# A change to a kernel

A Trainium2 kernel in Tile. Each change is traced through the code before it is run; then its result is given, and at the end why.

## The inputs

From the reference program:

~~~python
D_MODEL = 1024
BATCH = 1
SEQ = 512
DEPTH = 1
D_INNER = 2 * D_MODEL
D_ATTN = D_INNER // 2
D_SSM = D_INNER - D_ATTN
SB_HEAD_DIM = 64
SB_HEADS = D_ATTN // SB_HEAD_DIM
SSM_HEAD_DIM = 64
SSM_HEADS = D_SSM // SSM_HEAD_DIM
SSM_GROUPS = 2
SSM_STATE = 128
CONV_WIDTH = 4
SSD_CHUNK = 128
Q_BLOCK = 128
NORM_EPS = 1e-6
D_XBC = D_SSM + 2 * SSM_GROUPS * SSM_STATE
D_PROJ = 4 * D_ATTN + D_XBC + SSM_HEADS + D_SSM
DT_MIN = 1e-3
DT_MAX = 1e-1
CHUNK = 64
RET_HEADS = 4
RET_QK_DIM = 256
RET_V_DIM = 256
RET_QK = RET_HEADS * RET_QK_DIM
RET_V = RET_HEADS * RET_V_DIM
POOL_WINDOWS = (2, 4, 8, 16)
POOL_GROUPS = 4
POOL_GROUP_DIM = 256
POOL_WIDTH = POOL_GROUPS * POOL_GROUP_DIM
N_BRANCH = 2
IN_WIDTH = 2 * RET_QK + 2 * RET_V + POOL_WIDTH + N_BRANCH * D_MODEL
D_FF = 2816
ROPE_BASE = 10000.0
FFN_RES_WEIGHT = 0.5
_drawn_inputs = setup_inputs
def setup_inputs(seed=0):
    out = dict(first_inputs(seed))
    for name, value in second_inputs(seed + 1).items():
        if name != "x":
            out[name + "_2"] = value
    return out
def setup_inputs(seed=0):
    import zlib
    import numpy as np
    out = dict(_drawn_inputs(seed))
    spreads = {}
    factors = {'conv_b': 6.617,
     'd_skip': 3.422,
     'norm_ffn1_2': 5.904,
     'norm_mix_2': 3.879,
     'gate_bias_2': 8.0,
     'pool_scale_2': 19.307,
     'norm_ffn2_2': 34.146,
     'norm_final_2': 24.101}
    for name, (base, spread) in spreads.items():
        noise = np.random.default_rng([zlib.crc32(name.encode()), seed]).standard_normal(out[name].shape)
        drawn = base * np.exp(spread * noise) if base else spread * noise
        out[name] = jnp.asarray(drawn.astype(out[name].dtype))
    for name, factor in factors.items():
        out[name] = (out[name] * factor).astype(out[name].dtype)
    return out
~~~

## The kernel

This version passes the check below.

~~~python
import math
from collections import deque
from contextlib import ExitStack
import numpy as np
import concourse.bass as bass
import concourse.tile as tile
from concourse import mybir
F32 = mybir.dt.float32
F32R = mybir.dt.float32r
AF = mybir.ActivationFunctionType
ALU = mybir.AluOpType
PSUM = bass.MemoryType.PSUM
DRAM = bass.MemoryType.DRAM
P = 128
S = 512
D = 1024
KD = D // P
EPS = 1e-6
NEG = -1.0e30
FF = 2816
NF = FF // P
FH = NF // 2
ZC = (0, 346, 692, 1040)
SLOTS = (55, 16, 4)
WARM = (10, 18, 8, 5)
VEC = {}
def _vec_layout():
    n = 0
    for name, w in (
        ("gin", 8), ("bsh", 8), ("bsc", 8), ("bgt", 8), ("cw0", 12), ("cw1", 12), ("cw2", 12),
        ("cw3", 12), ("cb", 12), ("sbg", 8), ("ssg", 8), ("gf", 8), ("g1", 8), ("gm", 8), ("gb0", 8),
        ("gb1", 8), ("ps", 8), ("g2", 8), ("gfin", 8), ("dtb", 16), ("alog", 16), ("dsk", 16),
    ):
        VEC[name] = (n, w)
        n += w
    return n
NVEC = _vec_layout()
def program(tc, A, out, dump=None):
    nc = tc.nc
    PE, ACT, DVE, POOL, SP = nc.tensor, nc.scalar, nc.vector, nc.gpsimd, nc.sync
    es = ExitStack()
    cst = es.enter_context(tc.tile_pool(name="cst", bufs=1))
    sml = es.enter_context(tc.tile_pool(name="sml", bufs=2))
    act = es.enter_context(tc.tile_pool(name="act", bufs=A["_slots"][0]))
    wk = es.enter_context(tc.tile_pool(name="wk", bufs=A["_slots"][1]))
    wr = es.enter_context(tc.tile_pool(name="wr", bufs=4))
    wh = es.enter_context(tc.tile_pool(name="wh", bufs=3))
    wl = es.enter_context(tc.tile_pool(name="wl", bufs=3))
    pp = es.enter_context(tc.tile_pool(name="pp", bufs=8, space=PSUM))
    dr = es.enter_context(tc.tile_pool(name="dr", bufs=1, space=DRAM))
    es.enter_context(tc.manual_schedule(engines={mybir.EngineType.PE}))
    uid = [0]
    def nm(s):
        uid[0] += 1
        return f"{s}_{uid[0]}"
    def a(dt=F32, name="a", shape=(P, S)):
        return act.tile(list(shape), dt, tag="a", name=nm(name))
    def k_(dt=F32, name="k", shape=(P, S)):
        return wk.tile(list(shape), dt, tag="k", name=nm(name))
    def tbl(shape=(P, S)):
        return sml.tile(list(shape), F32, tag="tb", name=nm("tb"), bufs=A["_slots"][2])
    def small(shape, name, dt=F32, bufs=2):
        return sml.tile(list(shape), dt, tag=name, name=nm(name), bufs=bufs)
    def const(shape, name, dt=F32):
        return cst.tile(list(shape), dt, tag=name, name=name)
    def ps_(name="ps"):
        return pp.tile([P, S], F32, tag="p", name=nm(name))
    def after(later, earlier):
        tc.add_manual_dep(
            later.ins, earlier.ins.name,
            mybir.DependencyInfo(mybir.DependencyClass.Sync, mybir.DependencyReason.DATA), reason="order of loads")
    def mm(o, l, r, start, stop):
        PE.matmul(o, l, r, start=start, stop=stop)
    def mm3(o, w, x, start, stop):
        mm(o, w[0], x[0], start, False)
        mm(o, w[0], x[1], False, False)
        mm(o, w[1], x[0], False, stop)
    def cp(o, i, scale=None):
        if scale is None:
            ACT.copy(o, i)
        else:
            ACT.activation(o, i, AF.Copy, scale=scale)
    def lo(l, src, h, scale=None):
        if scale is None:
            return DVE.tensor_sub(l, src, h.bitcast(F32))
        return DVE.scalar_tensor_tensor(l, src, scale, h.bitcast(F32), op0=ALU.mult, op1=ALU.subtract)
    def split_into(h, l, src, scale=None):
        cp(h, src, scale)
        return lo(l, src, h, scale)
    def split(src, scale=None, name="s"):
        h, l = a(F32R, name + "h"), a(F32R, name + "l")
        split_into(h, l, src, scale)
        return h, l
    def wload(ap, n, dep=None, order=None):
        r = wr.tile([P, 1024], F32, tag="wr", name=nm("wr"))
        d = SP.dma_start(r[:, :n], ap)
        if dep is not None:
            after(d, dep)
        h = wh.tile([P, 1024], F32R, tag="wh", name=nm("wh"))
        l = wl.tile([P, 1024], F32R, tag="wl", name=nm("wl"))
        i = ACT.copy(h[:, :n], r[:, :n])
        j = DVE.tensor_sub(l[:, :n], r[:, :n], h[:, :n].bitcast(F32))
        if order is not None:
            after(i, order[0])
            after(j, order[1])
        return h, l
    class Stream:
        def __init__(self, ap, units):
            self.ap, self.units, self.i, self.cur = ap, units, 0, None
        def next(self):
            c, o = divmod(self.i, 8)
            if o == 0:
                n = 128 * min(8, self.units - self.i)
                self.cur = wload(self.ap[c, :, :n], n)
            self.i += 1
            return tuple(t[:, o * 128 : o * 128 + 128] for t in self.cur)
    queue = deque()
    def adv(n=10**9):
        while n > 0 and queue:
            try:
                n -= next(queue[0])
            except StopIteration:
                queue.popleft()
    def drain(job):
        while job in queue:
            adv(1)
    def put(job):
        queue.append(job)
        return job
    def proj(stream, xs, fin):
        ps = ps_("mp")
        for k, x in enumerate(xs):
            mm3(ps, stream.next(), x, k == 0, k == len(xs) - 1)
            yield 1
        fin(ps)
    def modeb(aps, n, xs, fin, side=None):
        pss = [ps_("mb") for _ in range(4)]
        for kk, ap in enumerate(aps):
            w = wload(ap, 2 * n)
            if side is not None:
                side(kk)
            for t in range(4):
                for k2 in range(2):
                    k = 2 * kk + k2
                    xh, xl = (x[:, t * P : (t + 1) * P] for x in xs[k])
                    h, l = (u[:, k2 * n : (k2 + 1) * n] for u in w)
                    o = pss[t][:, :n]
                    mm(o, xh, h, k == 0, False)
                    mm(o, xh, l, False, False)
                    mm(o, xl, h, False, k == KD - 1)
                if kk == len(aps) - 1:
                    fin(t, pss[t])
                yield 2
    crow = const([1, D], "crow")
    SP.dma_start(crow, A["c"])
    vec = const([P, NVEC], "vec")
    SP.dma_start(vec, A["vec"])
    cm = const([P, 320], "cm")
    SP.dma_start(cm, A["cm"])
    ident, triu = cm[:, 0:128], cm[:, 128:256]
    def V(name, j=None, w=1):
        b, n = VEC[name]
        return vec[:, b : b + n] if j is None else vec[:, b + j : b + j + w]
    ones = const([P, P], "ones")
    POOL.memset(ones, 1.0)
    mhalf = const([P, 4], "mhalf")
    POOL.memset(mhalf, -0.5)
    zcol = const([P, 1], "zcol")
    POOL.memset(zcol, 0.0)
    def colsum(sq, more=None, cols=range(4), pc=None):
        if pc is None:
            pc = ps_("pc")
        for j in cols:
            ts = [sq[:, j * P : (j + 1) * P]]
            if more is not None:
                ts.append(more[:, (j - cols[0]) * P : (j - cols[0] + 1) * P])
            for n, t in enumerate(ts):
                mm(pc[:, j : j + 1], t, ones[:, 0:1], n == 0, n == len(ts) - 1)
        return pc[:, 0:4]
    def rsq(src, inv_n, name="rc", dst=None):
        n = src.shape[1]
        t = small([P, 4], name + "t")[:, 0:n]
        DVE.tensor_scalar(t, src, inv_n, EPS, op0=ALU.mult, op1=ALU.add)
        r = small([P, 4], name)[:, 0:n] if dst is None else dst
        POOL.tensor_tensor(r, t, mhalf[:, 0:n], op=ALU.pow)
        return r
    def bcast(col, order=None):
        n = col.shape[1]
        dg = k_(F32, "dg")[:, : n * P]
        i = DVE.tensor_tensor(
            dg.rearrange("p (j t) -> p j t", j=n),
            ident.unsqueeze(1).to_broadcast([P, n, P]),
            col.unsqueeze(2).to_broadcast([P, n, P]), op=ALU.mult)
        if order is not None:
            after(i, order[0])
            after(order[1], i)
        pb = ps_("pb")[:, : n * P]
        mm(pb, ones, dg, True, True)
        return pb
    def sbuf(pb, name="rb", scale=None):
        r = a(F32, name)
        if scale is None:
            ACT.copy(r, pb)
        else:
            ACT.mul(r, pb, scale)
        return r
    def square(src, scale=None, name="sq"):
        t = k_(F32, name)
        if scale is None:
            ACT.activation(t, src, AF.Square)
        else:
            ACT.activation(t, src, AF.Square, scale=scale)
        return t
    def accum(acc, t, eng=DVE):
        if acc is None:
            return t
        n = k_(F32, "ssq")
        eng.tensor_add(n, acc, t)
        return n
    warm = ps_("warm")
    def warmup(n):
        for _ in range(n):
            mm(warm[:, 0:P], ones, ones, True, True)
    warmup(WARM[0])
    cact = const([P, D], "cact")
    silus = []
    for n in range(2):
        pb = ps_("pb")
        mm(pb, ones[0:1, :], crow[:, 512 * n : 512 * n + 512], True, True)
        silus.append(ACT.activation(cact[:, 512 * n : 512 * n + 512], pb, AF.Silu))
    bsc1 = const([P, 8], "bsc1")
    DVE.tensor_scalar(bsc1, V("bsc"), 1.0, None, op0=ALU.add)
    def matvec(src, col, dep=None):
        w = wr.tile([P, D], F32, tag="wr", name=nm("wa"))
        d = SP.dma_start(w, src)
        if dep is not None:
            after(d, dep)
        return DVE.scalar_tensor_tensor(w, w, 1.0, cact, op0=ALU.mult, op1=ALU.mult, accum_out=col)
    gs, sh, gate = const([P, 8], "gs"), const([P, 8], "sh"), const([P, 8], "gate")
    mv = const([P, 24], "mv")
    def modulation(k, dep=None, order=None):
        first = matvec(A["ada"][0, k], mv[:, k : k + 1], dep)
        if order is not None:
            after(first, order)
        second = matvec(A["ada"][1, k], mv[:, 8 + k : 9 + k], dep)
        DVE.tensor_add(sh[:, k : k + 1], mv[:, k : k + 1], V("bsh", k))
        DVE.scalar_tensor_tensor(gs[:, k : k + 1], mv[:, 8 + k : 9 + k], bsc1[:, k : k + 1], V("gin", k), op0=ALU.add, op1=ALU.mult)
        return first, second
    warmup(WARM[1])
    x0 = []
    sq = None
    for k in range(KD):
        t = a(F32, "x")
        SP.dma_start(t, A["xT"][k])
        x0.append(t)
        s = k_(F32, "sq")
        last = ACT.activation(s, t, AF.Square)
        if k in (2, 4):
            after(silus[k // 2 - 1], last)
        sq = accum(sq, s)
    pc = colsum(sq)
    warmup(WARM[2])
    rt = small([P, 4], "rct")
    order = DVE.tensor_scalar(rt, pc, 1.0 / D, EPS, op0=ALU.mult, op1=ALU.add)
    rc = small([P, 4], "rc")
    POOL.tensor_tensor(rc, rt, mhalf, op=ALU.pow)
    Rp = bcast(rc, modulation(0, order=order))
    Rb = sbuf(Rp)
    warmup(WARM[3])
    hx = []
    start_ps = [ps_("mp") for _ in range(6)]
    for k in range(KD):
        dep = last if k > 0 else None
        if k > 0:
            modulation(k, dep, order[1])
        h, l = a(F32R, "hxh"), a(F32R, "hxl")
        gk, sk = gs[:, k : k + 1], sh[:, k : k + 1]
        if k < 2:
            j = DVE.scalar_tensor_tensor(x0[k], x0[k], gk, Rp, op0=ALU.mult, op1=ALU.mult)
            i = ACT.activation(h, x0[k], AF.Identity, bias=sk)
            order = order if k else (i, j)
            DVE.scalar_tensor_tensor(l, x0[k], sk, h.bitcast(F32), op0=ALU.add, op1=ALU.subtract)
        else:
            POOL.tensor_tensor(x0[k], x0[k], Rb, op=ALU.mult)
            ACT.activation(x0[k], x0[k], AF.Identity, bias=sk, scale=gk)
            split_into(h, l, x0[k])
        hx.append((h, l))
        w = wload(A["wst"][k], 768, dep, order if k else None)
        for n, (i, j) in enumerate(((0, 0), (1, 0), (0, 1))):
            for m in range(6):
                mm(start_ps[m], w[i][:, m * P : (m + 1) * P], hx[k][j], k == 0 and n == 0, k == KD - 1 and n == 2)
    xbc = []
    def conv(ps, m):
        t = a(F32, "xbc")
        ACT.activation(t, ps, AF.Identity, bias=V("cb", m), scale=V("cw3", m))
        for s in (1, 2, 3):
            DVE.scalar_tensor_tensor(t[:, s:], ps[:, : S - s], V(f"cw{3 - s}", m), t[:, s:], op0=ALU.mult, op1=ALU.add)
        ACT.activation(t, t, AF.Silu)
        xbc.append(t)
    for m in range(6):
        conv(start_ps[m], m)
    st = Stream(A["wxbc"], 48)
    for m in range(6, 12):
        put(proj(st, hx, lambda ps, m=m: conv(ps, m)))
    zs = [[a(F32, "zs") for _ in range(2)] for _ in range(4)]
    xdtb = const([P, 4, 16], "xdtb")
    def z_part(s):
        c0, c1 = ZC[s], ZC[s + 1]
        def fin(t, ps):
            if s == 0:
                DVE.tensor_add(xdtb[:, t, :], ps[:, 0:16], V("dtb"))
            for half in range(2):
                b, e = max(c0 - 16, 512 * half, 0), min(c1 - 16, 512 * half + 512)
                if b < e:
                    ACT.activation(zs[t][half][:, b - 512 * half : e - 512 * half], ps[:, b + 16 - c0 : e + 16 - c0], AF.Silu)
        return put(modeb([A[f"wz{s}"][k] for k in range(4)], c1 - c0, hx, fin))
    zjobs = [z_part(s) for s in range(3)]
    VS = [[None] * 4 for _ in range(4)]
    def gate_part(m):
        matvec(A["ada"][2, m], mv[:, 16 + m : 17 + m])
        if m == 7:
            DVE.tensor_add(gate, mv[:, 16:24], V("bgt"))
    def v_part(half):
        def fin(t, ps):
            for u in range(2):
                vt = a(F32R, "VS", (P, 4, P))
                src = ps[:, 256 * u : 256 * u + 256].rearrange("p (h d) -> p h d", h=4)
                split_into(vt[:, :, 0:64], vt[:, :, 64:128], src)
                VS[t][2 * half + u] = vt
        return put(modeb([A["wv"][half, k] for k in range(4)], 512, hx, fin, lambda kk: gate_part(4 * half + kk)))
    vjobs = [v_part(half) for half in range(2)]
    adv(56)
    xtok = []
    for c in range(4):
        xtok.append([])
        for half in range(2):
            pt = ps_("pt")
            for i in range(4):
                PE.transpose(pt[:, i * P : (i + 1) * P], xbc[4 * half + i][:, c * P : (c + 1) * P], ident)
            t = a(F32, "xtok")
            ACT.copy(t, pt)
            xtok[c].append(t)
            adv(2)
    drain(zjobs[0])
    nA = const([P, 16], "nA")
    after(ACT.activation(nA, V("alog"), AF.Exp), last)
    xf = xdtb.rearrange("p c h -> p (c h)")
    e = const([P, 64], "sp_e")
    DVE.scalar_tensor_tensor(e, xf, -1.0, xf, op0=ALU.mult, op1=ALU.min)
    ACT.activation(e, e, AF.Exp)
    q = const([P, 64], "sp_q")
    DVE.tensor_scalar(q, e, 2.0, None, op0=ALU.add)
    DVE.reciprocal(q, q)
    DVE.tensor_mul(e, e, q)
    e2 = const([P, 64], "sp_e2")
    DVE.tensor_mul(e2, e, e)
    DVE.tensor_scalar(q, e2, 1.0 / 15, None, op0=ALU.mult)
    for n in (13, 11, 9, 7, 5, 3):
        DVE.scalar_tensor_tensor(q, q, 1.0 / n, e2, op0=ALU.add, op1=ALU.mult)
    DVE.scalar_tensor_tensor(q, q, 1.0, e, op0=ALU.add, op1=ALU.mult)
    dt = const([P, 4, 16], "dt")
    dtf = dt.rearrange("p c h -> p (c h)")
    DVE.tensor_scalar(dtf, xf, 0.0, None, op0=ALU.max)
    DVE.scalar_tensor_tensor(dtf, q, 2.0, dtf, op0=ALU.mult, op1=ALU.add)
    ld = const([P, 4, 16], "ld")
    DVE.scalar_tensor_tensor(ld, dt, -1.0, nA.unsqueeze(1).to_broadcast([P, 4, 16]), op0=ALU.mult, op1=ALU.mult)
    ldf = ld.rearrange("p c h -> p (c h)")
    adv(10)
    pr = ps_("pr")
    mm(pr[0:64, 0:P], ldf, triu, True, True)
    acr = const([64, P], "acr")
    ACT.copy(acr, pr[0:64, 0:P])
    acd = dr.tile([64, P], F32, tag="acd", name="acd")
    SP.dma_start(acd, acr)
    pa = ps_("pa")
    mm(pa[:, 0:64], triu, ldf, True, True)
    ac = const([P, 64], "ac")
    ACT.copy(ac, pa[:, 0:64])
    nac = const([P, 64], "nac")
    DVE.tensor_scalar(nac, ac, -1.0, None, op0=ALU.mult)
    eac = const([P, 64], "eac")
    ACT.activation(eac, ac, AF.Exp)
    BT, CT = xbc[8:10], xbc[10:12]
    ssum = const([P, 8], "ssum")
    sst = const([P, 8], "sst")
    ssr = const([P, 4], "ssr")
    def h8(ap):
        return ap.rearrange("p (h q) -> p h q", h=8)
    def b8(col):
        return col.unsqueeze(2).to_broadcast([P, 8, 64])
    pend = []
    def post():
        for c in pend:
            for g in range(2):
                y = xtok[c][g]
                DVE.tensor_mul(y, y, zs[c][g])
                s = k_(F32, "sq")
                ACT.activation(s, y, AF.Square, accum_out=ssum[:, 2 * c + g : 2 * c + g + 1])
            DVE.tensor_add(sst[:, c : c + 1], ssum[:, 2 * c : 2 * c + 1], ssum[:, 2 * c + 1 : 2 * c + 2])
            DVE.tensor_scalar(sst[:, 4 + c : 5 + c], sst[:, c : c + 1], 1.0 / D, EPS, op0=ALU.mult, op1=ALU.add)
            POOL.tensor_tensor(ssr[:, c : c + 1], sst[:, 4 + c : 5 + c], mhalf[:, 0:1], op=ALU.pow)
            for g in range(2):
                ACT.mul(xtok[c][g], xtok[c][g], ssr[:, c : c + 1])
        pend.clear()
    prev = None
    for c in range(4):
        ck = slice(c * P, (c + 1) * P)
        rb = []
        for hq in range(4):
            t = tbl((P, 4, P))
            r0 = c * 16 + hq * 4
            SP.dma_start(t, acd[r0 : r0 + 4, :].unsqueeze(0).to_broadcast([P, 4, P]))
            rb.append(t)
        tot = small([P, 16], "tot")
        for hq in range(4):
            DVE.tensor_copy(tot[:, 4 * hq : 4 * hq + 4], rb[hq][:, :, P - 1 : P].rearrange("p h o -> p (h o)"))
        acc = ac[:, c * 16 : c * 16 + 16]
        pcb = ps_("pcb")
        for g in range(2):
            mm(pcb[:, g * P : (g + 1) * P], BT[g][:, ck], CT[g][:, ck], True, True)
        if c < 3:
            for g in range(2):
                PE.transpose(pcb[:, 256 + g * P : 256 + (g + 1) * P], BT[g][:, ck], ident)
        cbt = k_(F32, "cbt")
        ACT.copy(cbt, pcb) if c < 3 else ACT.copy(cbt[:, 0:256], pcb[:, 0:256])
        cbs, btm = cbt[:, 0:256], cbt[:, 256:512]
        if c < 3:
            dend = small([P, 16], "dend")
            DVE.tensor_sub(dend, tot, acc)
            ACT.activation(dend, dend, AF.Exp)
            cdec = small([P, 16], "cdec")
            ACT.activation(cdec, tot, AF.Exp)
        xdt, xt = [], []
        for g in range(2):
            hs = slice(8 * g, 8 * g + 8)
            t = k_(F32, "xdt")
            DVE.tensor_tensor(h8(t), h8(xtok[c][g]), b8(dt[:, c, hs]), op=ALU.mult)
            xdt.append(t)
            POOL.tensor_tensor(h8(xtok[c][g]), h8(xtok[c][g]), b8(V("dsk")[:, hs]), op=ALU.mult)
            if c < 3:
                t = k_(F32, "xt")
                DVE.tensor_tensor(h8(t), h8(xdt[g]), b8(dend[:, hs]), op=ALU.mult)
                xt.append(t)
        for hq in range(4):
            t = rb[hq]
            POOL.affine_select(t, t, pattern=[[0, 4], [1, P]], compare_op=ALU.is_ge, fill=NEG, base=0, channel_multiplier=-1)
            for h in range(4):
                hc = c * 16 + 4 * hq + h
                ACT.activation(t[:, h, :], t[:, h, :], AF.Exp, bias=nac[:, hc : hc + 1])
            g = hq // 2
            DVE.tensor_tensor(t, t, cbs[:, g * P : (g + 1) * P].unsqueeze(1).to_broadcast([P, 4, P]), op=ALU.mult)
        adv(4)
        if c > 0:
            for g in range(2):
                po = ps_("po")
                mm(po, CT[g][:, ck], prev[g], True, True)
                t = k_(F32, "yo")
                DVE.tensor_tensor(h8(t), h8(po), b8(eac[:, c * 16 + 8 * g : c * 16 + 8 * g + 8]), op=ALU.mult)
                DVE.tensor_add(xtok[c][g], xtok[c][g], t)
        adv(4)
        if c < 3:
            new = []
            for g in range(2):
                pst = ps_("pst")
                mm(pst, btm[:, g * P : (g + 1) * P], xt[g], True, True)
                t = a(F32, "prev")
                if c == 0:
                    ACT.copy(t, pst)
                else:
                    DVE.tensor_tensor(h8(t), h8(prev[g]), b8(cdec[:, 8 * g : 8 * g + 8]), op=ALU.mult)
                    DVE.tensor_add(t, t, pst)
                new.append(t)
            prev = new
        adv(6)
        for g in range(2):
            y = xtok[c][g]
            yp = ps_("yp")
            for h in range(8):
                hh = 8 * g + h
                mm(yp[:, h * 64 : h * 64 + 64], rb[hh // 4][:, hh % 4, :], xdt[g][:, h * 64 : h * 64 + 64], True, True)
            DVE.tensor_add(y, y, yp)
            adv(4)
        pend.append(c)
        if zjobs[2] not in queue:
            post()
    drain(zjobs[2])
    post()
    adv(6)
    ys = []
    for i in range(8):
        pt = ps_("pty")
        for c in range(4):
            PE.transpose(pt[:, c * P : (c + 1) * P], xtok[c][i // 4][:, (i % 4) * P : (i % 4 + 1) * P], ident)
        ys.append((a(F32R, "ysh"), a(F32R, "ysl")))
        ys_done = split_into(*ys[i], pt, V("ssg", i))
        adv(3)
    adv()
    if dump is not None:
        dump("ys", [t[0] for t in ys])
    so1 = Stream(A["wo1s"], 64)
    half1 = [dr.tile([P, S], F32, tag=f"x1_{m}", name=f"x1_{m}") for m in range(8)]
    def ssm_out(ps, m):
        xr = tbl()
        SP.dma_start(xr, A["xT"][m])
        DVE.scalar_tensor_tensor(xr, ps, gate[:, m : m + 1], xr, op0=ALU.mult, op1=ALU.add)
        SP.dma_start(half1[m], xr)
    for m in range(8):
        put(proj(so1, ys, lambda ps, m=m: ssm_out(ps, m)))
    sq_, sk_, sz_ = Stream(A["wq"], 64), Stream(A["wk"], 64), Stream(A["wza"], 64)
    QS, KH, KL, os_, szs = {}, {}, {}, {}, {}
    def q_fin(ps, j):
        for e in range(2):
            own, oth = slice(64 * e, 64 * e + 64), slice(64 - 64 * e, 128 - 64 * e)
            t = a(F32R, "QS")
            ACT.mul(t[own], ps[own], 0.125)
            lo(t[oth], ps[own], t[own], 0.125)
            QS[2 * j + e] = t
    def k_fin(ps, j):
        for e in range(2):
            own, oth = slice(64 * e, 64 * e + 64), slice(64 - 64 * e, 128 - 64 * e)
            t, u = a(F32R, "KH"), a(F32R, "KL")
            ACT.copy(t[own], ps[own])
            ACT.copy(t[oth], ps[own])
            lo(u[own], ps[own], t[own])
            lo(u[oth], ps[own], t[own])
            KH[2 * j + e], KL[2 * j + e] = t, u
    def z_fin(ps, j):
        sz = a(F32, "sz")
        ACT.activation(sz, ps, AF.Sigmoid)
        DVE.tensor_mul(sz, sz, ps)
        szs[j] = sz
        gated(j)
    def gated(j):
        if j in szs and j in os_ and os_[j][1] == 2:
            DVE.tensor_mul(szs[j], szs[j], os_[j][0])
    kjobs = []
    for j in range(8):
        put(proj(sq_, hx, lambda ps, j=j: q_fin(ps, j)))
        kjobs.append(put(proj(sk_, hx, lambda ps, j=j: k_fin(ps, j))))
        if j >= 2:
            put(proj(sz_, hx, lambda ps, j=j - 2: z_fin(ps, j)))
    for j in (6, 7):
        zlast = put(proj(sz_, hx, lambda ps, j=j: z_fin(ps, j)))
    osq = None
    W = {}
    def scores(i):
        w = {}
        for bank in ([(3, 0)], [(2, 0), (0, 384)], [(1, 0)]):
            z = ps_("z")
            end = 0
            for qb, off in bank:
                n = (qb + 1) * P
                zz = z[:, off : off + n]
                end = off + n
                qs = QS[i][:, qb * P : qb * P + P]
                mm(zz, qs, KH[i][:, 0:n], True, False)
                mm(zz, qs, KL[i][:, 0:n], False, True)
            om, be = k_(F32, "om"), k_(F32, "be")
            ACT.activation(om[:, :end], z[:, :end], AF.Sigmoid, scale=-1.0)
            ACT.activation(be[:, :end], z[:, :end], AF.Sigmoid)
            for qb, off in bank:
                n = (qb + 1) * P
                for t, fill in ((om, 1.0), (be, 0.0)):
                    d = t[:, off + n - P : off + n]
                    POOL.affine_select(d, d, pattern=[[-1, P]], compare_op=ALU.is_gt, fill=fill, base=0, channel_multiplier=1)
                o = om[:, off : off + n][:, ::-1]
                DVE.tensor_tensor_scan(o, o, zcol.to_broadcast([P, n]), 1.0, op0=ALU.mult, op1=ALU.add)
                DVE.tensor_tensor(be[:, off : off + n - 1], be[:, off : off + n - 1], om[:, off + 1 : off + n], op=ALU.mult)
                w[qb] = be[:, off : off + n]
        W[i] = w
    def transposed(i):
        w, wT = W[i], {}
        for bank in ([(0, 0)], [(1, 0), (3, 384)], [(2, 0)]):
            pt = ps_("pw")
            end = 0
            for kb, off in bank:
                for qb in range(3, kb - 1, -1):
                    cc = off + (qb - kb) * P
                    PE.transpose(pt[:, cc : cc + P], w[qb][:, kb * P : kb * P + P], ident)
                    end = max(end, cc + P)
            th, tl = k_(F32R, "wTh"), k_(F32R, "wTl")
            split_into(th[:, :end], tl[:, :end], pt[:, :end])
            for kb, off in bank:
                n = (4 - kb) * P
                wT[kb] = (th[:, off : off + n], tl[:, off : off + n])
        W[i] = wT
    def mix_values(i):
        nonlocal osq
        j, e = divmod(i, 2)
        po = ps_("po")
        for kb in range(4):
            v = VS[kb][i // 4][:, i % 4, :]
            mm(po[:, kb * P : S], v, W[i][kb][0], kb == 0, False)
            mm(po[:, kb * P : S], v, W[i][kb][1], False, kb == 3)
        if e == 0:
            os_[j] = [a(F32, "o"), 0]
        o = os_[j][0]
        tmp = k_(F32, "tmp")
        ACT.copy(tmp[0:64], po[64:128])
        DVE.tensor_add(o[64 * e : 64 * e + 64], po[0:64], tmp[0:64])
        os_[j][1] += 1
        if e == 1:
            osq = accum(osq, square(o), POOL if j < 6 else DVE)
            gated(j)
    for i in range(16):
        drain(kjobs[i // 2])
        scores(i)
        adv(4)
        if i > 0:
            mix_values(i - 1)
        adv(4)
        transposed(i)
        adv(3)
    adv()
    so2 = Stream(A["wo1a"], 64)
    ya = [split(szs[j], V("sbg", j), name="ya") for j in range(7)]
    pss = [ps_("mp") for _ in range(3)]
    keep = []
    Ra = None
    gc1 = const([P, 8], "gc1")
    DVE.tensor_mul(gc1, V("gf"), V("g1"))
    s1 = s2 = None
    res, xs = [], []
    def attn_out(ps, m):
        nonlocal s1, s2
        xr = tbl()
        SP.dma_start(xr, half1[m])
        t = k_(F32, "t")
        DVE.tensor_mul(t, ps, Ra)
        r = a(F32, "res")
        DVE.scalar_tensor_tensor(r, t, gate[:, m : m + 1], xr, op0=ALU.mult, op1=ALU.add)
        res.append(r)
        eng = DVE if m >= 6 else POOL
        xs.append(split(r, gc1[:, m : m + 1], name="xs"))
        s1 = accum(s1, square(r), eng)
        s2 = accum(s2, square(r, V("gf", m)), eng)
    for m in range(3):
        for k in range(7):
            mm3(pss[m], so2.next(), ya[k], k == 0, False)
            if m == 0 and k == 1:
                mix_values(15)
                ya.append(split(szs[7], V("sbg", 7), name="ya"))
        keep.append(so2.next())
        if m == 1:
            pc = colsum(osq)
        if m >= 1:
            mm3(pss[m - 1], keep[m - 1], ya[7], False, True)
    mm3(pss[2], keep[2], ya[7], False, True)
    Ra = sbuf(bcast(rsq(pc, 1.0 / D)))
    for m in range(3):
        attn_out(pss[m], m)
    for m in range(3, 8):
        put(proj(so2, ya, lambda ps, m=m: attn_out(ps, m)))
    adv()
    if dump is not None:
        dump("y1", res)
    ff = {}
    def ffn(xs, win, wout, norm, gnext, last=False):
        si, so = Stream(win, 2 * NF * 8), Stream(wout, NF * 8)
        nxt = []
        ff["prev"], ff["ssq"] = ff.get("ssq"), None
        for half in range(2):
            aa = []
            for f in range(FH):
                pg, pu = ps_("mp"), ps_("mp")
                for n, ps in enumerate((pg, pu)):
                    for k in range(KD):
                        mm3(ps, si.next(), xs[k], k == 0, k == KD - 1)
                        if half == 0 and f == 0 and (n, k) in ((0, 6), (1, 6)):
                            norm(n)
                g = k_(F32, "g")
                DVE.tensor_mul(g, pg, ff["Rb"])
                ACT.activation(g, g, AF.Silu)
                DVE.tensor_mul(g, g, pu)
                aa.append(split(g, name="aa"))
            for m in range(8):
                if last and half == 1 and m == 7:
                    return aa, so
                ps = ps_("mp")
                for k in range(FH):
                    mm3(ps, so.next(), aa[k], k == 0, k == FH - 1)
                t = k_(F32, "t")
                DVE.tensor_mul(t, ps, ff["Rh"])
                DVE.tensor_add(res[m], res[m], t)
                if half == 1:
                    if gnext is not None:
                        nxt.append(split(res[m], V(gnext, m), name="xs"))
                    ff["ssq"] = accum(ff["ssq"], square(res[m]), DVE if m >= 6 else POOL)
        return nxt
    def norm1(n):
        if n == 0:
            ff["p1"], ff["p2"] = colsum(s1), colsum(s2)
            return
        R1 = rsq(ff["p1"], 1.0 / D, "R1")
        rr = small([P, 4], "rr")
        DVE.tensor_mul(rr, R1, R1)
        v2 = small([P, 4], "v2")
        DVE.tensor_mul(v2, ff["p2"], rr)
        R2 = rsq(v2, 1.0 / D, "R2")
        Rt = small([P, 4], "Rt")
        DVE.tensor_mul(Rt, R1, R2)
        pb = bcast(Rt)
        ff["Rb"], ff["Rh"] = sbuf(pb), sbuf(pb, scale=0.5)
        R1b = bcast(R1)
        for m in range(8):
            DVE.scalar_tensor_tensor(res[m], res[m], V("gf", m), R1b, op0=ALU.mult, op1=ALU.mult)
    def norm2(n):
        if n == 0:
            ff["p1"] = colsum(ff["prev"])
            return
        pb = bcast(rsq(ff["p1"], 1.0 / D))
        ff["Rb"], ff["Rh"] = sbuf(pb), sbuf(pb, scale=0.5)
    us = ffn(xs, A["f1i"], A["f1o"], norm1, "gm")
    spill = []
    for m in range(8):
        d = dr.tile([P, S], F32, tag=f"h1_{m}", name=f"h1_{m}")
        SP.dma_start(d, res[m])
        spill.append(d)
    if dump is not None:
        dump("h1", res)
    Rc = const([P, 4], "Rc")
    sqk = Stream(A["w2qk"], 128)
    vts, sgs, qts, kts, rgs = {}, {}, {}, {}, {}
    def v2_part(hp):
        vts[hp], sgs[hp] = [], []
        def fin_v(t, ps):
            vts[hp].append(split(ps, Rc[:, t : t + 1], name="v2"))
        def fin_g(t, ps):
            g = a(F32, "sg")
            ACT.activation(g, ps, AF.Silu, scale=Rc[:, t : t + 1])
            sgs[hp].append(g)
        put(modeb([A["w2v"][hp, k] for k in range(4)], 512, us, fin_v))
        put(modeb([A["w2g"][hp, k] for k in range(4)], 512, us, fin_g))
    def qk_part(h, d):
        hold = []
        def fin(ps):
            hold.append(ps)
            if len(hold) == 2:
                p1, p2 = hold
                t = [k_(F32, "ro") for _ in range(4)]
                DVE.tensor_mul(t[0], p1, cosR)
                DVE.tensor_mul(t[2], p1, sinR)
                DVE.tensor_mul(t[1], p2, sinR)
                DVE.tensor_mul(t[3], p2, cosR)
                DVE.tensor_sub(t[0], t[0], t[1])
                DVE.tensor_add(t[2], t[2], t[3])
                d[h] = [split(t[0], name="rt"), split(t[2], name="rt")]
        put(proj(sqk, us, fin))
        return put(proj(sqk, us, fin))
    ready = {}
    for hp in range(2):
        v2_part(hp)
        for h in (2 * hp, 2 * hp + 1):
            qk_part(h, qts)
            ready[h] = qk_part(h, kts)
    adv(6)
    pc = colsum(ff["ssq"])
    rsq(pc, 1.0 / D, dst=Rc)
    adv(8)
    pb = bcast(Rc)
    Rb = sbuf(pb, "Rb2")
    cosR, sinR = a(F32, "cosR"), a(F32, "sinR")
    for t, n in ((cosR, 0), (sinR, 1)):
        tt = tbl()
        SP.dma_start(tt, A["rot"][n])
        DVE.tensor_mul(t, tt, Rb)
    def ret_scores(h):
        qt, kt = qts[h], kts[h]
        Dt = tbl()
        SP.dma_start(Dt, A["dec"][h])
        sc = {}
        for bank in ([(0, 0)], [(1, 0), (3, 384)], [(2, 0)]):
            ps = ps_("sc")
            f, th, tl = k_(F32, "scf"), k_(F32R, "sch"), k_(F32R, "scl")
            end = 0
            for kb, off in bank:
                n = (4 - kb) * P
                o = ps[:, off : off + n]
                for d in range(2):
                    mm3(o, tuple(u[:, kb * P : kb * P + P] for u in kt[d]), tuple(u[:, kb * P : S] for u in qt[d]), d == 0, d == 1)
                DVE.tensor_mul(f[:, off : off + n], o, Dt[:, 0:n])
                end = off + n
            split_into(th[:, :end], tl[:, :end], f[:, :end])
            for kb, off in bank:
                sc[kb] = (th, tl, off)
            adv(2)
        return sc
    def ret_values(h, sc):
        vt, sg = vts[h // 2], sgs[h // 2]
        rs = small([P, 4], "rs")
        pos = []
        for half in range(2):
            po = ps_("ro")
            pos.append(po)
            for tb2 in range(2):
                tb = 2 * half + tb2
                o = po[:, 256 * tb2 : 256 * tb2 + 256]
                for kb in range(tb + 1):
                    th, tl, off = sc[kb]
                    cc = off + (tb - kb) * P
                    vh, vl = (u[:, 256 * (h % 2) : 256 * (h % 2) + 256] for u in vt[kb])
                    mm(o, th[:, cc : cc + P], vh, kb == 0, False)
                    mm(o, th[:, cc : cc + P], vl, False, False)
                    mm(o, tl[:, cc : cc + P], vh, False, kb == tb)
                s = k_(F32, "sq")
                ACT.activation(s[:, 0:256], o, AF.Square, accum_out=rs[:, tb : tb + 1])
            adv(3)
        rc = rsq(rs, 1.0 / 256, "rcr")
        rg = []
        for half in range(2):
            t = a(F32, "rg")
            for tb2 in range(2):
                tb = 2 * half + tb2
                DVE.scalar_tensor_tensor(
                    t[:, 256 * tb2 : 256 * tb2 + 256], pos[half][:, 256 * tb2 : 256 * tb2 + 256], rc[:, tb : tb + 1],
                    sg[tb][:, 256 * (h % 2) : 256 * (h % 2) + 256], op0=ALU.mult, op1=ALU.mult)
            rg.append(t)
        rgs[h] = rg
    sp = Stream(A["w2p"], 64)
    pds = [[] for _ in range(4)]
    def pool_fin(ps, g):
        p = k_(F32, "p")
        DVE.tensor_mul(p, ps, Rb)
        cur, step = p, 1
        for _ in range(g + 1):
            n = k_(F32, "pw")
            DVE.tensor_add(n[:, step:], cur[:, step:], cur[:, : S - step])
            POOL.tensor_copy(n[:, 0:step], cur[:, 0:step])
            cur, step = n, step * 2
        POOL.tensor_tensor(cur[:, 0:16], cur[:, 0:16], cm[:, 256 + 16 * g : 272 + 16 * g], op=ALU.mult)
        d = k_(F32, "pd")
        DVE.scalar_tensor_tensor(d, cur, 1.0 / 2 ** (g + 1), p, op0=ALU.mult, op1=ALU.subtract)
        pds[g].append(split(d, name="pd"))
    for m in range(8):
        put(proj(sp, us, lambda ps, m=m: pool_fin(ps, m // 2)))
    for h in range(4):
        drain(ready[h])
        adv(6)
        sc = ret_scores(h)
        adv(5)
        ret_values(h, sc)
    adv(8)
    rets = []
    for h in range(4):
        for i in range(2):
            pt = ps_("rt")
            for tb in range(4):
                c0 = 256 * (tb % 2) + i * P
                PE.transpose(pt[:, tb * P : (tb + 1) * P], rgs[h][tb // 2][:, c0 : c0 + P], ident)
            rets.append(split(pt, name="ret"))
            adv(2)
    adv()
    if dump is not None:
        dump("rets", [t[0] for t in rets])
    sg0, sg1 = Stream(A["w2g0"], 64), Stream(A["w2g1"], 64)
    sru, spu, so_ = Stream(A["wru"], 64), Stream(A["wpu"], 64), Stream(A["w2o"], 64)
    pw = Stream(A["pw"], 16)
    mg, mh, pol = [], [], []
    def gate_fin(ps, name, m, dst):
        g = a(F32, "mg")
        DVE.tensor_mul(g, ps, Rb)
        ACT.activation(g, g, AF.Sigmoid, bias=V(name, m))
        dst.append(g)
    def ret_fin(ps, m):
        DVE.tensor_mul(mg[m], mg[m], ps)
    g1s = []
    def pol_fin(ps, m):
        g = g1s[m]
        DVE.tensor_mul(g, g, ps)
        DVE.tensor_add(g, g, mg[m])
        mh.append(split(g, name="mh"))
    for m in range(8):
        put(proj(sg0, us, lambda ps, m=m: gate_fin(ps, "gb0", m, mg)))
        put(proj(sru, rets, lambda ps, m=m: ret_fin(ps, m)))
    adv()
    for g in range(4):
        for i in range(2):
            put(proj(pw, pds[g], lambda ps, n=2 * g + i: pol.append(split(ps, V("ps", n), name="pol"))))
    adv()
    if dump is not None:
        dump("pol", [t[0] for t in pol])
    for m in range(8):
        put(proj(sg1, us, lambda ps, m=m: gate_fin(ps, "gb1", m, g1s)))
        put(proj(spu, pol, lambda ps, m=m: pol_fin(ps, m)))
    adv()
    xs = []
    ff["ssq"] = None
    def mix_out(ps, m):
        hr = tbl()
        SP.dma_start(hr, spill[m])
        res[m] = a(F32, "res")
        DVE.tensor_add(res[m], hr, ps)
        xs.append(split(res[m], V("g2", m), name="xs"))
        ff["ssq"] = accum(ff["ssq"], square(res[m]), DVE if m >= 6 else POOL)
    for m in range(8):
        put(proj(so_, mh, lambda ps, m=m: mix_out(ps, m)))
    adv()
    if dump is not None:
        dump("h2", res)
    aa, so = ffn(xs, A["f2i"], A["f2o"], norm2, None, last=True)
    w = [so.next() for _ in range(FH)]
    ssq7 = ff["ssq"]
    for m in range(7):
        ACT.mul(res[m], res[m], V("gfin", m))
    HS = S // 2
    pend = None
    for hf in range(3):
        if hf < 2:
            c = slice(hf * HS, hf * HS + HS)
            ps = ps_("mp")
            for k in range(FH):
                mm3(ps[:, 0:HS], w[k], tuple(u[:, c] for u in aa[k]), k == 0, k == FH - 1)
                if k == 8 and pend is not None:
                    pend()
            t = k_(F32, "t")
            DVE.tensor_mul(t[:, 0:HS], ps[:, 0:HS], ff["Rh"][:, c])
            DVE.tensor_add(res[7][:, c], res[7][:, c], t[:, 0:HS])
            s = k_(F32, "sq")
            ACT.activation(s[:, 0:HS], res[7][:, c], AF.Square)
            ACT.mul(res[7][:, c], res[7][:, c], V("gfin", 7))
            def finish(hf=hf, c=c, s=s):
                cols = (2 * hf, 2 * hf + 1)
                pc = colsum(ssq7, s, cols)
                pb = bcast(rsq(pc[:, 2 * hf : 2 * hf + 2], 1.0 / D))
                rb = k_(F32, "rbf")
                ACT.copy(rb[:, 0:HS], pb)
                for m2 in range(4):
                    t = k_(F32, "out", (P, 2, HS))
                    for u in range(2):
                        m = 2 * m2 + u
                        if m2 == 3:
                            POOL.tensor_tensor(t[:, u, :], res[m][:, c], rb[:, 0:HS], op=ALU.mult)
                        else:
                            DVE.tensor_tensor(t[:, u, :], res[m][:, c], pb, op=ALU.mult)
                    SP.dma_start(out[hf, m2], t)
            pend = finish
    pend()
    es.close()
def _units(w, halves=1):
    k, m = w.shape[0] // P, w.shape[1] // P
    b = w.reshape(halves, k // halves, P, m, P).transpose(0, 3, 1, 2, 4).reshape(-1, P, P)
    return _chunks(b)
def _chunks(b):
    n = -(-len(b) // 8) * 8
    if n != len(b):
        b = np.concatenate([b, np.zeros((n - len(b), P, P), b.dtype)])
    return np.ascontiguousarray(b.reshape(n // 8, 8, P, P).transpose(0, 2, 1, 3)).reshape(n // 8, P, 8 * P)
def _pairs(w):
    n = w.shape[1]
    return np.ascontiguousarray(w.reshape(4, 2, P, n).transpose(0, 2, 1, 3)).reshape(4, P, 2 * n)
def _tables():
    f = np.float32
    cm = np.zeros((P, 320), f)
    cm[:, 0:128] = np.eye(P)
    cm[:, 128:256] = np.triu(np.ones((P, P)))
    t = np.arange(16)
    for g in range(4):
        w = 2 ** (g + 1)
        cm[:, 256 + 16 * g : 272 + 16 * g] = (w / np.minimum(t + 1.0, w)).astype(f)
    inv = (f(10000.0) ** (-np.arange(128, dtype=f) / f(128))).astype(f)
    ang = np.arange(S, dtype=f)[None, :] * inv[:, None]
    rot = np.stack([np.cos(ang), np.sin(ang)]).astype(f)
    s, tt = np.arange(P)[:, None], np.arange(S)[None, :]
    keep = (tt // 64) >= (s // 64)
    dec = np.stack([
        np.where(keep, np.exp(np.log(1.0 - 2.0 ** (-5.0 - h)) * np.abs(tt - s)), 0.0) / 16.0 for h in range(4)
    ]).astype(f)
    return cm, rot, dec
def prepare(i):
    i = {k: np.asarray(v) for k, v in i.items()}
    o = {}
    o["xT"] = np.ascontiguousarray(i["x"][0].T).reshape(KD, P, S)
    def col(v):
        return v.reshape(-1, P).T
    def rep(v):
        return np.broadcast_to(v.reshape(1, -1), (P, v.size))
    b = i["b_ada"][0]
    cw = i["conv_w"][0]
    parts = {
        "gin": col(i["norm_in_gain"][0]), "bsh": col(b[0:D]), "bsc": col(b[D : 2 * D]),
        "bgt": col(b[2 * D :]), "cw0": col(cw[0]), "cw1": col(cw[1]), "cw2": col(cw[2]), "cw3": col(cw[3]),
        "cb": col(i["conv_b"][0]), "sbg": col(i["sb_norm_gain"][0]), "ssg": col(i["ssm_norm_gain"][0]),
        "gf": col(i["norm_f_gain"]), "g1": col(i["norm_ffn1_2"][0]), "gm": col(i["norm_mix_2"][0]),
        "gb0": col(i["gate_bias_2"][0, 0]), "gb1": col(i["gate_bias_2"][0, 1]), "ps": col(i["pool_scale_2"][0]),
        "g2": col(i["norm_ffn2_2"][0]), "gfin": col(i["norm_final_2"]), "dtb": rep(i["dt_bias"][0]),
        "alog": rep(i["a_log"][0]), "dsk": rep(i["d_skip"][0]),
    }
    o["vec"] = np.ascontiguousarray(np.concatenate([parts[n] for n in VEC], axis=1))
    o["cm"], o["rot"], o["dec"] = _tables()
    o["c"] = np.ascontiguousarray(i["c"])
    o["ada"] = np.ascontiguousarray(i["w_ada"][0].T).reshape(3, 8, P, D)
    w = i["w_in"][0]
    o["wq"], o["wk"], o["wza"] = (_units(w[:, n * D : (n + 1) * D]) for n in (0, 1, 3))
    o["wv"] = np.stack([_pairs(w[:, 2 * D + 512 * n : 2 * D + 512 * n + 512]) for n in range(2)])
    x0 = 4 * D
    o["wst"] = np.ascontiguousarray(w[:, x0 : x0 + 768]).reshape(8, P, 768)
    o["wxbc"] = _units(w[:, x0 + 768 : x0 + 1536])
    zd = w[:, x0 + 1536 :]
    for n in range(3):
        o[f"wz{n}"] = _pairs(zd[:, ZC[n] : ZC[n + 1]])
    wo = i["w_out"][0]
    o["wo1a"], o["wo1s"] = _units(wo[:D]), _units(wo[D:])
    def ffi(w):
        w = w.reshape(8, P, 2, NF, P).transpose(3, 2, 0, 1, 4)
        return _chunks(np.ascontiguousarray(w).reshape(-1, P, P))
    o["f1i"], o["f2i"] = ffi(i["ffn1_w_in_2"][0]), ffi(i["ffn2_w_in_2"][0])
    o["f1o"], o["f2o"] = _units(i["ffn1_w_out_2"][0], 2), _units(i["ffn2_w_out_2"][0], 2)
    w = i["w_in_2"][0]
    qk = w[:, : 2 * D].reshape(8, P, 2, 4, 2, P).transpose(3, 2, 4, 0, 1, 5)
    o["w2qk"] = _chunks(np.ascontiguousarray(qk).reshape(-1, P, P))
    o["w2v"] = np.stack([_pairs(w[:, 2 * D + 512 * n : 2 * D + 512 * n + 512]) for n in range(2)])
    o["w2g"] = np.stack([_pairs(w[:, 3 * D + 512 * n : 3 * D + 512 * n + 512]) for n in range(2)])
    o["w2p"], o["w2g0"], o["w2g1"] = (_units(w[:, n * D : (n + 1) * D]) for n in (4, 5, 6))
    pw = i["pool_w_2"][0].reshape(4, 2, P, 2, P).transpose(0, 3, 1, 2, 4)
    o["pw"] = _chunks(np.ascontiguousarray(pw).reshape(-1, P, P))
    o["wru"], o["wpu"], o["w2o"] = _units(i["w_ret_up_2"][0]), _units(i["w_pool_up_2"][0]), _units(i["w_out_2"][0])
    return o
def gather(y):
    return np.ascontiguousarray(y.transpose(0, 4, 1, 3, 2)).reshape(1, S, D)
def kernel(**inputs):
    import concourse.bacc as bacc
    from concourse.bass_utils import run_bass_kernel_spmd
    nc = bacc.Bacc("TRN2", target_bir_lowering=False, num_devices=1)
    arrays, A = {}, {"_slots": SLOTS}
    for name, v in prepare(inputs).items():
        arrays[f"in_{name}"] = v
        A[name] = nc.dram_tensor(f"in_{name}", v.shape, mybir.dt.from_np(v.dtype), kind="ExternalInput").ap()
    out = nc.dram_tensor("out_T", (2, 4, P, 2, S // 2), F32, kind="ExternalOutput").ap()
    with tile.TileContext(nc) as tc:
        program(tc, A, out)
    r = run_bass_kernel_spmd(nc, [arrays], core_ids=[0])
    return gather(np.asarray(r.results[0]["out_T"]))
~~~

## The check

Each version is built for the chip and then run in the instruction-level simulator with its race detector on. The run must end, and the outputs must be finite and agree with the reference within bounds. A version can fail by a data race, a semaphore race, a deadlock, NaN or inf, wrong values, a read of memory that it has not written, or a refusal by the build. The simulator fills memory that was never written with NaN and refuses most reads of bytes that still belong to an earlier tile. Tile gives a tile its slot at its first write; tiles of one tag take their slots in the order in which the code first writes them, while other ready work may be reordered; a deadlock over slots is found when the kernel is built.

## Change 1, to the kernel above

~~~diff
--- before.py
+++ after.py
@@ -22,7 +22,7 @@
 FH = NF // 2
 ZC = (0, 346, 692, 1040)
 SLOTS = (55, 16, 4)
-WARM = (10, 18, 8, 5)
+WARM = (24, 26, 8, 5)
 VEC = {}
 def _vec_layout():
     n = 0
@@ -151,12 +151,9 @@
                 if kk == len(aps) - 1:
                     fin(t, pss[t])
                 yield 2
+    vec = const([P, NVEC], "vec")
+    cm = const([P, 320], "cm")
     crow = const([1, D], "crow")
-    SP.dma_start(crow, A["c"])
-    vec = const([P, NVEC], "vec")
-    SP.dma_start(vec, A["vec"])
-    cm = const([P, 320], "cm")
-    SP.dma_start(cm, A["cm"])
     ident, triu = cm[:, 0:128], cm[:, 128:256]
     def V(name, j=None, w=1):
         b, n = VEC[name]
@@ -221,15 +218,7 @@
     def warmup(n):
         for _ in range(n):
             mm(warm[:, 0:P], ones, ones, True, True)
-    warmup(WARM[0])
-    cact = const([P, D], "cact")
-    silus = []
-    for n in range(2):
-        pb = ps_("pb")
-        mm(pb, ones[0:1, :], crow[:, 512 * n : 512 * n + 512], True, True)
-        silus.append(ACT.activation(cact[:, 512 * n : 512 * n + 512], pb, AF.Silu))
     bsc1 = const([P, 8], "bsc1")
-    DVE.tensor_scalar(bsc1, V("bsc"), 1.0, None, op0=ALU.add)
     def matvec(src, col, dep=None):
         w = wr.tile([P, D], F32, tag="wr", name=nm("wa"))
         d = SP.dma_start(w, src)
@@ -246,18 +235,31 @@
         DVE.tensor_add(sh[:, k : k + 1], mv[:, k : k + 1], V("bsh", k))
         DVE.scalar_tensor_tensor(gs[:, k : k + 1], mv[:, 8 + k : 9 + k], bsc1[:, k : k + 1], V("gin", k), op0=ALU.add, op1=ALU.mult)
         return first, second
+    x0 = [a(F32, "x") for _ in range(KD)]
+    for k in range(KD):
+        SP.dma_start(x0[k], A["xT"][k])
+        if k == 1:
+            SP.dma_start(crow, A["c"])
+    SP.dma_start(vec, A["vec"])
+    SP.dma_start(cm, A["cm"])
+    scr = const([P, 1], "scr")
+    ACT.activation(scr, zcol, AF.Silu)
+    warmup(WARM[0])
+    cact = const([P, D], "cact")
+    silus = []
+    for n in range(2):
+        pb = ps_("pb")
+        mm(pb, ones[0:1, :], crow[:, 512 * n : 512 * n + 512], True, True)
+        silus.append(ACT.activation(cact[:, 512 * n : 512 * n + 512], pb, AF.Silu))
     warmup(WARM[1])
-    x0 = []
     sq = None
     for k in range(KD):
-        t = a(F32, "x")
-        SP.dma_start(t, A["xT"][k])
-        x0.append(t)
         s = k_(F32, "sq")
-        last = ACT.activation(s, t, AF.Square)
-        if k in (2, 4):
-            after(silus[k // 2 - 1], last)
+        last = ACT.activation(s, x0[k], AF.Square)
+        if k in (4, 5):
+            after(silus[k - 4], last)
         sq = accum(sq, s)
+    DVE.tensor_scalar(bsc1, V("bsc"), 1.0, None, op0=ALU.add)
     pc = colsum(sq)
     warmup(WARM[2])
     rt = small([P, 4], "rct")
@@ -285,7 +287,7 @@
             ACT.activation(x0[k], x0[k], AF.Identity, bias=sk, scale=gk)
             split_into(h, l, x0[k])
         hx.append((h, l))
-        w = wload(A["wst"][k], 768, dep, order if k else None)
+        w = wload(A["wst"][k], 768, dep, order)
         for n, (i, j) in enumerate(((0, 0), (1, 0), (0, 1))):
             for m in range(6):
                 mm(start_ps[m], w[i][:, m * P : (m + 1) * P], hx[k][j], k == 0 and n == 0, k == KD - 1 and n == 2)
~~~

### Trace

1. The diff, hunk by hunk.
 - `WARM`: the first two counts go from 10, 18 to 24, 26. Touches the single `warm` PSUM tile.
 - `vec`, `cm`, `crow`: the `const` calls are reordered and the three loads leave this place.
 - The first warmup, `cact`, the silus and the `bsc1` computation leave their place.
 - After `modulation`: the eight `x0` tiles (tag `a`) are made in a list. The loads run x0[0], x0[1], crow, x0[2] to x0[7], vec, cm. A new `scr` [P,1] gets a Silu of `zcol`. Warmup and silus follow.
 - Square loop: no loads any more, and the manual edges become k=4 to silus[0] and k=5 to silus[1]. `bsc1` is computed after the loop.
 - `wload(A["wst"][k], 768, dep, order)`: k=0 now passes `order` too.

2. Write before read for the moved constants. `ident`, `triu` and `V` only form views, so they access nothing. The first read of `vec` is `DVE.tensor_scalar(bsc1, V("bsc"), ...)`, after `SP.dma_start(vec, A["vec"])`. The first read of `cm` is `ident` inside `bcast(rc, ...)`, also after its load. `crow` is read by the `ones[0:1, :]` matmuls, after the crow load. `bsc1` is first read in `modulation(0, ...)`, which is called after `rt`, while its write stands before `colsum(sq)`. Every read follows its write in program order, so Tile sees it as read-after-write and makes the semaphores.

3. The new ACT instruction: `ACT.activation(scr, zcol, AF.Silu)`. `zcol` is [P,1] F32 in SBUF, filled by `POOL.memset(zcol, 0.0)` further up. The output is [P,1] F32 in SBUF, and ScalarE may read and write SBUF. `scr` is never read, so it only needs its own bytes. Silu(0) is 0, finite. Its neighbours are Silu and Square activations that share no operand with it.

4. Does `scr` still fit? The total is close, so bytes per partition are added. act: 55 × 2048 = 112640. wk: 16 × 2048 = 32768. wr: 4 × 4096 = 16384. wh and wl: 6 × 4096 = 24576. `tb`: 4 × 2048 = 8192. Together 194560. Small tiles in `sml`: twelve [P,4] tags × 2 × 32 = 768, and three [P,16] tags × 2 × 64 = 384, giving 195712.
 Constants: crow and cact 8192, vec (220 columns) 896 padded, cm 1280, ones 512, mhalf and zcol 64, bsc1/gs/sh/gate 128, mv 96, xdtb 256, nA 64, sp_e/sp_q/sp_e2 768, dt and ld 512, acr 512, ac/nac/eac 768, ssum/sst/ssr 96, gc1 and Rc 64, scr 32. That is 14240. The total is 209952. The Trainium skill's SBUF page gives about 208 KiB usable, 212992, so roughly 3040 remain and a 32-byte addition fits.

5. Slots of tag `a`. Before, the x tiles were first written inside the Square loop, and now by eight consecutive DMAs; in both cases they are the first eight tiles of the tag. The next first write is `Rb`. With 55 slots none of these waits.

6. Do the new edges close a cycle? silus[0] now waits for Square of x0[4], and silus[1] for Square of x0[5]. Each Square reads only `x0[k]` and writes a `k` slot. By k=5 the `k` tiles are s0 to s5 and five sums, eleven of 16, and by k=7 fifteen, so no slot is waited for. The sums need only DVE and earlier squares. No Square reads `cact`, `pb` or anything from PE. So the edges run from Squares to silus and nothing comes back.

7. PE is scheduled by hand in code order: 24 warm matmuls, two `pb`, 26 warm, colsum, 8 warm, the bcast, 5 warm, then start_ps. Does PE block on something that needs a later PE instruction? The `pb` matmuls need only `crow` and `ones`. Banks: warm 1, pb 2 and 3, pc 4, the bcast 5, leaving three for start_ps; the six tiles need three more. The two pb banks free after the silus, pc after `rt`, and warm after its last matmul, which precedes start_ps. All happen without a start_ps matmul. `warm` is still written first of all PSUM tiles, and its accesses are all by one engine. The larger counts only repeat the same write.

8. `order` at k=0. Before the loop `order` is the single instruction `rt`; would `order[0]` fail on it? The `k < 2` branch executes `order = order if k else (i, j)` before `wload`, so at k=0 it is already the pair. At k=1 and later it is unchanged. The call is legal.

9. The new edges at k=0: copy of w0 after `i` (the `h` activation), subtraction after `j`. `j` needs Rp and `gs[:,0]`; `i` needs `j` and `sh[:,0]`. Those need the two modulation(0) matvecs, whose order is rt, first, dg, second. None reads w0, `wh` or `wl`.
 The four `wr` slots go to wa0, wa0', w0, wa1. wa1' takes wa0's slot after the first matvec. w1 takes wa0''s after the second. At worst wa2 takes w0's, which now waits for `i` and `j`. Is a load needed by `i` or `j` queued behind wa2? They need x0, crow, vec, cm, wa0, wa0', all loaded earlier. For the last trip, k=7, slots free by the same matvecs and splits. No cycle.

10. The `dep` for k>0 is `last`, Square of x0[7]. It waits only on the x loads, which now stand before every weight load on SP, so the deferred loads cannot hold it. The later `after(..., last)` on `nA` still names it.

11. Values. x0, crow, vec and cm get the same sources, the squares are summed in the same order, and `bsc1` is the same expression. In-place writes to `x0[k]` come after the Square reads in trace order, so Tile orders them. Nothing numerical moves.

12. The riskiest change is the extra ordering of w0 behind `(i, j)` together with the silu edges onto later Squares. It is closed by `order = order if k else (i, j)` standing ahead of `wload`, and by the Squares reading only `x0[k]`. Tightest resource is SBUF, with about 3 KB left. The forecast is a pass.

Verdict before the run: it passes the check (chance of passing: 93 in 100).

### Result

The version passed the check.

## Why change 1 passed

A near version read memory that it had not written, or went out of bounds:

~~~text
RuntimeError: Attempt to read data for sbuf tensor crow_85 (id: 8) accessed memory that's uninitialized
~~~

From that version to this one:

~~~diff
--- before.py
+++ after.py
@@ -219,13 +219,4 @@
         for _ in range(n):
             mm(warm[:, 0:P], ones, ones, True, True)
-    scr = const([P, 1], "scr")
-    ACT.activation(scr, zcol, AF.Silu)
-    warmup(WARM[0])
-    cact = const([P, D], "cact")
-    silus = []
-    for n in range(2):
-        pb = ps_("pb")
-        mm(pb, ones[0:1, :], crow[:, 512 * n : 512 * n + 512], True, True)
-        silus.append(ACT.activation(cact[:, 512 * n : 512 * n + 512], pb, AF.Silu))
     bsc1 = const([P, 8], "bsc1")
     def matvec(src, col, dep=None):
@@ -245,20 +236,28 @@
         DVE.scalar_tensor_tensor(gs[:, k : k + 1], mv[:, 8 + k : 9 + k], bsc1[:, k : k + 1], V("gin", k), op0=ALU.add, op1=ALU.mult)
         return first, second
+    x0 = [a(F32, "x") for _ in range(KD)]
+    for k in range(KD):
+        SP.dma_start(x0[k], A["xT"][k])
+        if k == 1:
+            SP.dma_start(crow, A["c"])
+    SP.dma_start(vec, A["vec"])
+    SP.dma_start(cm, A["cm"])
+    scr = const([P, 1], "scr")
+    ACT.activation(scr, zcol, AF.Silu)
+    warmup(WARM[0])
+    cact = const([P, D], "cact")
+    silus = []
+    for n in range(2):
+        pb = ps_("pb")
+        mm(pb, ones[0:1, :], crow[:, 512 * n : 512 * n + 512], True, True)
+        silus.append(ACT.activation(cact[:, 512 * n : 512 * n + 512], pb, AF.Silu))
     warmup(WARM[1])
-    x0 = []
     sq = None
     for k in range(KD):
-        t = a(F32, "x")
-        SP.dma_start(t, A["xT"][k])
-        x0.append(t)
-        if k == 1:
-            SP.dma_start(crow, A["c"])
         s = k_(F32, "sq")
-        last = ACT.activation(s, t, AF.Square)
+        last = ACT.activation(s, x0[k], AF.Square)
         if k in (4, 5):
             after(silus[k - 4], last)
         sq = accum(sq, s)
-    SP.dma_start(vec, A["vec"])
-    SP.dma_start(cm, A["cm"])
     DVE.tensor_scalar(bsc1, V("bsc"), 1.0, None, op0=ALU.add)
     pc = colsum(sq)
~~~

The place most easily broken is `crow`. The block with `pb` and `silus` reads `crow[:, 512 * n : 512 * n + 512]` on PE, while the change moves `SP.dma_start(crow, A["c"])` far down the program. Tile derives its dependencies from the order in which the code traces accesses, so a load traced after its reader becomes a later write and the reader has no producer to wait for.

In the tested version the load stands inside the `for k in range(KD)` loop of x loads, at `if k == 1:`. That loop precedes `warmup(WARM[0])` and the two `pb` matmuls. Each matmul is therefore ordered behind the load.

The near version had the matmul block above `bsc1 = const([P, 8], "bsc1")` and the `crow` load below it, in the Square loop. Its message names tensor `crow_85` as uninitialized, which matches that order. The rule comes from Tile's tracking of accesses in trace order; the message confirms the effect.

`vec` and `cm` are loaded before `bsc1` is computed and before `bcast` reads `ident`, in both versions. The new manual edges close no cycle: each Square reads only its `x0[k]`, and at k = 0 neither `i` nor `j`, nor anything they wait for, reads the weight tile whose split now waits for them.

The trace in hindsight. The forecast was right. Step 2 decided it: it paired the first read of `crow`, `vec` and `cm` with a load traced earlier, which is the fault the near version had. Step 12 ranks the `order` edges and the silu edges as the riskiest point; the near run shows that the `crow` load was the place that broke, and step 2 had closed it.

Recounted: 209952 bytes of SBUF and about 2,900 left, and eleven k tiles by k = 5 and fifteen by k = 7, agree with the code. No step's conclusion is false; step 5 calls the x loads eight consecutive DMAs, though the `crow` load stands between the second and the third, and nothing rests on that. The pass settles that the space fits and that the edges close no cycle in the build; a chip run is not run.

To carry over. When a change moves the loads of constants in a Tile kernel, check for each constant that its load is still traced before its first reader, since a load traced later gives that reader nothing to wait for.
